# A change to a kernel

A Trainium2 kernel in raw Bass. Each change is traced through the code before it is run; then its result is given, and at the end why.

## The inputs

From the reference program:

~~~python
D_MODEL = 1024
BATCH = 1
SEQ = 256
DEPTH = 1
HEAD_DIM = 64
DSA_GROUPS = ((128, 1), (512, 4), (2048, 16))
DSA_HEADS_PER_GROUP = 4
DSA_HEADS = DSA_HEADS_PER_GROUP * len(DSA_GROUPS)
MOBA_HEADS = 8
MOBA_BLOCK = 256
MOBA_TOPK = 3
MOBA_Q_CHUNK = 64
D_FF = ((8 * D_MODEL // 3 + 127) // 128) * 128
DSA_WIDTH = DSA_HEADS * HEAD_DIM
MOBA_WIDTH = MOBA_HEADS * HEAD_DIM
DSA_OUT = DSA_HEADS_PER_GROUP * HEAD_DIM
IN_WIDTH = 3 * DSA_WIDTH + 3 * MOBA_WIDTH + 2 * D_MODEL
EPS = 1e-6
NEG = -1e30
f32 = jnp.float32
DEPTH_2 = 2
N_Q_A = 16
N_KV_A = 2
GROUP_A = N_Q_A // N_KV_A
WINDOW = 128
BLOCK = 128
N_H_B = 16
ROT_DIM = HEAD_DIM // 4
ROPE_THETA = 500000.0
D_FF_2 = -(-8 * D_MODEL // (3 * 256)) * 256
N_MIXERS = 2
N_A = (DEPTH_2 + 1) // 2
N_B = DEPTH_2 // 2
QKV_A = (N_Q_A + 2 * N_KV_A) * HEAD_DIM
QKV_B = 3 * N_H_B * HEAD_DIM
_drawn_inputs = setup_inputs
def setup_inputs(seed=0):
    out = dict(first_inputs(seed))
    for name, value in second_inputs(seed + 1).items():
        if name != "x":
            out[name + "_2"] = value
    return out
def setup_inputs(seed=0):
    import zlib
    import numpy as np
    out = dict(_drawn_inputs(seed))
    spreads = {}
    factors = {'norm_ffn1': 5.695,
     'norm_mix': 6.612,
     'norm_ffn2': 7.26,
     'norm_final': 2.768,
     'ada_b_2': 3.764,
     'norm1_g_2': 4.204,
     'q_norm_a_2': 8.0,
     'k_norm_a_2': 8.0,
     'sinks_a_2': 32.297,
     'norm2_g_2': 6.08}
    for name, (base, spread) in spreads.items():
        noise = np.random.default_rng([zlib.crc32(name.encode()), seed]).standard_normal(out[name].shape)
        drawn = base * np.exp(spread * noise) if base else spread * noise
        out[name] = __import__('jax').numpy.asarray(drawn.astype(out[name].dtype))
    for name, factor in factors.items():
        out[name] = (out[name] * factor).astype(out[name].dtype)
    return out
~~~

## The kernel

This version passes the check below. Parts that the changes do not touch are left out, as marked.

~~~python
from contextlib import ExitStack
import numpy as np
import concourse.bass as bass
from concourse import mybir
F32 = mybir.dt.float32
F32R = mybir.dt.float32r
I32 = mybir.dt.int32
ALU = mybir.AluOpType
ACT = mybir.ActivationFunctionType
AX = mybir.AxisListType
P = 128
T = 256
D = 1024
C = D // P
HD = 64
F = 2816
PAIRS = F // T
# ... lines 18 to 22 left out
HALF = D // 2
FFN_UNITS = 3 * PAIRS
SEG = 384
# ... lines 26 to 38 left out
def plan_slots():
# ... lines 40 to 44 left out
    slot, before, count = [], [], []
    for u in range(TOTAL):
# ... lines 47 to 50 left out
        elif name in ("qkv_b", "wo_b", "ffn3") or name == "ffn2" and i >= 1:
# ... lines 52 to 85 left out
ADA_FROM, ADA_PAIRS = 2, 8
MOD_JOBS = {}
for _q in range(ADA_PARTS):
    _f, _i = _q // 4, _q % 4
    for _half in range(2):
        MOD_JOBS[(PAIRS * _f + 4 + 2 * _i if _i < 3 else PAIRS * (_f + 1) + 2) + _half] = (_q, _half)
C_IDENT, C_ONES, C_TRI, C_INVF, C_EPS = 0, 128, 256, 384, 392
C_DIST = 396
N_DIST = 4
C_ALL = C_DIST + N_DIST * SEG
def constants():
# ... lines 97 to 107 left out
    for i, ok in enumerate(groups):
        out[:, C_DIST + i * SEG:C_DIST + (i + 1) * SEG] = np.where(ok, dist, BIG)
# ... lines 110 to 141 left out
def program(nc, inp, out):
    with ExitStack() as ctx:
# ... lines 144 to 151 left out
        x = sb("x", [P, 2, D])
        h_hi_t = sb("h_hi_t", [P, C, T], F32R)
        h_lo_t = sb("h_lo_t", [P, C, T], F32R)
        ada_raw = sb("ada_raw", [P, ADA_SLOTS, D])
        ada_acc = sb("ada_acc", [P, 2, D])
        gate = sb("gate", [P, 2, D])
        const = sb("const", [P, C_ALL])
# ... lines 159 to 170 left out
        ssq, std, rstd = sb("ssq", [P, 16]), sb("std", [P, 16]), sb("rstd", [P, 16])
        at = nc.sbuf_base
        at = (at + 31) // 32 * 32
        arena = sb("arena", [P, 4 + 46 * T + 4 * 3 * SEG])
        def overlay(name, first, shape, dt=F32):
            return nc.alloc_sbuf_tensor_at(name, shape, dt, offset=at + 4 * first)
        qkv = overlay("qkv", 0, [P, 46, T])
        soft = overlay("soft", 46 * T, [P, 3, 3, SEG])
        probT = overlay("probT", 46 * T + 9 * SEG, [P, 3, SEG])
        z_bufs = [overlay(f"z_buf{i}", (56 if i == 3 else 24 + 3 * i) * T, [P, 2, SEG]) for i in range(4)]
        sp_buf = overlay("sp_buf", 50 * T, [P, 2, 2, SEG])
        hid = overlay("hid", 0, [P, 2, 2, T])
        silu_g = overlay("silu_g", 4 * T, [P, 2, T])
        hid_hi = overlay("hid_hi", 6 * T, [P, 2, 2 * T], F32R)
        hid_lo = overlay("hid_lo", 10 * T, [P, 2, 2 * T], F32R)
        final_g = overlay("final_g", 14 * T, [P, D])
        raw_extra = [overlay(f"raw_extra{i}", (18 + 16 * i) * T, [P, UNIT]) for i in range(EXTRA)]
        lo_extra = [overlay(f"lo_extra{i}", (18 + 16 * i) * T, [P, UNIT], F32R) for i in range(EXTRA)]
        hi_extra = [overlay(f"hi_extra{i}", (26 + 16 * i) * T, [P, UNIT], F32R) for i in range(EXTRA)]
        junk = overlay("junk", 50 * T, [P, D])
        xn = overlay("xn", 56 * T, [P, 2, D])
        y_tok = overlay("y_tok", 0, [P, 2, 16, HD])
        q_turn = overlay("q_turn", 8 * T, [P, 8, T])
        k_turn = overlay("k_turn", 16 * T, [P, 2, T])
        q_tok = overlay("q_tok", 18 * T, [P, 2, 16, HD])
        k_tok = overlay("k_tok", 26 * T, [P, 2, 4, HD])
        qk_sq = overlay("qk_sq", 28 * T, [P, 2, 8, HD])
        rot = overlay("rot", 32 * T, [P, 2, 8, 16])
        soft_a = overlay("soft_a", 34 * T, [P, 4, 2, T])
        prob_a = overlay("prob_a", 42 * T, [P, 3, 4, P])
        v_one = overlay("v_one", 48 * T, [P, 2, 2, HD + 1])
        qk_sum = overlay("qk_sum", 54 * T, [P, 2, 18])
        qk_log = overlay("qk_log", 54 * T + 40, [P, 2, 18])
        qk_root = overlay("qk_root", 54 * T + 80, [P, 2, 18])
        q_scale = overlay("q_scale", 54 * T + 120, [P, 2, 16])
        top_neg = overlay("top_neg", 54 * T + 152, [P, 2, 16])
        sink_e = overlay("sink_e", 54 * T + 184, [P, 2, 16])
        below = overlay("below", 54 * T + 216, [P, 2, 16])
# ... lines 209 to 213 left out
        ident, ones = const[:, C_IDENT:C_IDENT + P], const[:, C_ONES:C_ONES + P]
        tri = const[:, C_TRI:C_TRI + P]
        eps = const[:, C_EPS:C_EPS + 1]
        def dist(i):
            return const[:, C_DIST + i * SEG:C_DIST + (i + 1) * SEG]
        def tok(t):
            return slice(t * P, (t + 1) * P)
        def half(h):
            return slice(h * HALF, (h + 1) * HALF)
# ... lines 223 to 230 left out
        cond_in, sinks_in, pos_in, final_in = sem("cond_in"), sem("sinks_in"), sem("pos_in"), sem("final_in")
# ... lines 232 to 251 left out
        S = {n: sem(f"st_{n}") for n in ("z", "zm", "abs", "e", "ln", "sp", "c", "ex", "a", "pv", "out")}
# ... lines 253 to 262 left out
        def hidT_count(f, p):
            return (PAIRS + 1) * f + p
# ... lines 265 to 268 left out
        def hid_count(f, p, t):
            first = {(0, 0): 0, (1, 0): 1, (0, 1): 2, (1, 1): 3} if f > 0 else {}
            return 2 * PAIRS * f + first.get((p, t), 2 * p + t) + 1
# ... lines 272 to 279 left out
        def ada_of_pair(g):
            f, p = g // PAIRS, g % PAIRS
            if f == 3 or not ADA_FROM <= p < ADA_FROM + ADA_PAIRS:
                return range(0)
            first = ADA_PER * (ADA_PAIRS * f + p - ADA_FROM)
            return range(first, first + ADA_PER)
        @block.sync
        def _(sp):
            def load(u):
                if u == 0:
                    for c in range(4):
                        sp.dma_start(raw[0][:, c * 512:(c + 1) * 512], inp["w"][0][:, c * 512:(c + 1) * 512]) \
                            .then_inc(first_loaded[c], 16)
                    return
                if u == BASE["ffn2"] + 1:
                    sp.wait_ge(G["turn"], 6)
                    sp.wait_ge(G["sum"], 6)
                elif u == BASE["ffn2"] + 2:
                    sp.wait_ge(G["pv"], 16)
                elif u == EXTRA_FIRST:
                    sp.wait_ge(h_lo, H_BASE["merged"] + 8)
                elif u == BASE["ffn3"] + 1:
                    sp.wait_ge(S["pv"], 8)
                wait(sp, unit_done, HELD[u] + 1)
                sp.dma_start(raw[SLOT[u]], inp["w"][u]).then_inc(w_loaded[SLOT[u]], 16)
            sp.dma_start(const[:, 0:P], inp["const"][:, 0:P]).then_inc(ident_in, 16)
            sp.dma_start(vecs[:, :], inp["vecs"]).then_inc(vec_loaded, 16)
            load(0)
            sp.dma_start(x[:, 1, :], inp["x"].rearrange("(t p) d -> p t d", p=P)[:, 1, :]).then_inc(x_loaded[1], 16)
            for u in range(1, TOTAL):
                if u == BASE["ffn1"] + 8:
                    sp.wait_ge(h_lo, H_BASE["merged"])
                    sp.dma_start(final_g[:, :], inp["final_g"].partition_broadcast(P)).then_inc(final_in, 16)
                    sp.wait_ge(A[0]["moved"], 8)
                    sp.dma_start(const[:, C_DIST:C_DIST + 2 * SEG], inp["masks"]).then_inc(mask2_in, 16)
                if u == BASE["ffn2"] + 8:
                    sp.wait_ge(x_new, X_BASE["wo_a"] + 4)
                    sp.dma_start(gate[:, 0, :], inp["ada_b"][1][2 * D:3 * D].partition_broadcast(P)) \
                        .then_inc(gate_in[0], 16)
                if u == BASE["ffn3"]:
                    sp.wait_ge(x_new, X_BASE["ffn2"] + 4)
                    sp.dma_start(gate[:, 1, :], inp["ada_b"][1][5 * D:6 * D].partition_broadcast(P)) \
                        .then_inc(gate_in[1], 16)
                load(u)
            for t in range(2):
                for h in range(2):
                    sp.wait_ge(x_new, X_BASE["ffn3"] + 2 * t + h + 1)
                    sp.dma_start(out[t * P:(t + 1) * P, half(h)], x[:, t, half(h)]).then_inc(stored, 16)
            sp.wait_ge(stored, 64)
        @block.gpsimd
        def _(pool):
            pool.memset(table[:, 0:1], 0.0).then_inc(zero_set, 1)
            pool.wait_ge(w_loaded[4], 16)
            for n in range(ADA_UNITS):
                q, k = n // C, n % C
                w = inp[f"ada_w_{q // 6}"].rearrange("(p k) n -> p k n", p=P)
                wait(pool, ada_used, n - ADA_SLOTS + 1)
                pool.dma_start(ada_raw[:, n % ADA_SLOTS, :], w[:, k, (q % 6) * D:(q % 6 + 1) * D]) \
                    .then_inc(ada_loaded[n % ADA_SLOTS], 16)
        @block.scalar
        def _(act):
            rows = inp["x"].rearrange("(t p) d -> p t d", p=P)
            act.dma_start(x[:, 0, :], rows[:, 0, :]).then_inc(x_loaded[0], 16)
            act.dma_start(const[:, P:C_DIST], inp["const"][:, P:C_DIST]).then_inc(const_in, 16)
            act.dma_start(cond[:, :], inp["c"].rearrange("(p k) -> p k", k=C)).then_inc(cond_in, 16)
            def late_inputs():
                act.dma_start(const[:, C_DIST:], inp["const"][:, C_DIST:]).then_inc(dist_in, 16)
                act.dma_start(sinks[:, :], inp["sinks"].partition_broadcast(P)).then_inc(sinks_in, 16)
                act.dma_start(pos_i[:, :], inp["positions"]).then_inc(pos_in, 16)
                for i, name in enumerate(("q_gain", "k_gain")):
                    act.dma_start(qk_gain[:, i, :], inp[name].partition_broadcast(P)).then_inc(sinks_in, 16)
                for i, q in enumerate(GATE):
                    act.dma_start(gate[:, i, :], inp["ada_b"][0][q * D:(q + 1) * D].partition_broadcast(P)) \
# ... lines 353 to 359 left out
            def load_table(function):
                tables.append(function)
                act.activation(table[:, len(tables):len(tables) + 1], table[:, 0:1], function)
# ... lines 363 to 369 left out
            def norm_root(n, t, squared=False):
                if not squared:
                    norm_square(n, t)
                i = ROOT[n, t]
                act.wait_ge(sq_ready, i + 1)
                act.activation(std[:, i:i + 1], ssq[:, i:i + 1], ACT.Sqrt, bias=eps, scale=1.0 / D) \
                    .then_inc(std_ready, 1)
            def two_squares(t):
                for n, ready, src in ((3, (x_new, X_BASE["ffn1"] + 2 * t + 2), x), (4, (x_gained, 2 * t + 2), xn)):
# ... lines 379 to 383 left out
            def two_roots(t):
                i = ROOT[3, t]
                act.wait_ge(sq_ready, i + 1)
                act.activation(std[:, i:i + 1], ssq[:, i:i + 1], ACT.Sqrt, bias=eps, scale=1.0 / D) \
                    .then_inc(std_ready, 1)
                act.wait_ge(both_sums, 3 * t + 3)
                i = ROOT[4, t]
                act.activation(std[:, i:i + 1], both[:, 2 + t:3 + t], ACT.Sqrt, scale=1.0 / D).then_inc(std_ready, 1)
            def norm_hi(n, t, h):
                for c in range(4 * h, 4 * h + 4):
# ... lines 394 to 398 left out
                    else:
                        act.wait_ge(h_mod, HM_BASE[n] + C * t + c + 1)
                        act.activation(h_hi_t[:, c, tok(t)], xn[:, t, c * P:(c + 1) * P], ACT.Copy).then_inc(h_hi, 1)
            def ffn(f, n, then):
                late = f < 2
                def silu(p, t):
                    if t == 0:
                        act.wait_ge(gu0_done, f * PAIRS + p + 1)
# ... lines 407 to 413 left out
                    act.activation(silu_g[:, t, :], ps[:, gu_bank(f, p, t), 0:T], ACT.Silu,
                                   scale=rstd[:, i:i + 1] if late else 1.0).then_inc(silu_done, 1)
# ... lines 416 to 429 left out
                if f == 0:
# ... lines 431 to 434 left out
                    act.activation(cond[:, :], cond[:, :], ACT.Silu).then_inc(cond_ready, 1)
# ... lines 436 to 450 left out
                    hi(u0 + 3 + AHEAD)
                    hi(u0 + 4 + AHEAD)
                for p in range(2, PAIRS - 1):
                    pair(p)
                    if f == 1 and p == 7:
                        sincos()
                p = PAIRS - 1
                end = u0 + FFN_UNITS
                hid_hi_of(p - 1, slice(0, 2 * T), hidT_count(f, p - 1) + 1)
                hi(end)
# ... lines 461 to 479 stand in the diff
                hid_hi_of(p, slice(T, 2 * T), hidT_count(f, p) + 2)
                if then == 4:
                    norm_hi(4, 0, 0)
                if then is not None:
                    norm_hi(then, 0, 1)
                hi(end + 3)
                if then is not None and then != 4:
                    norm_root(then, 1)
            def rows_then(stage, n):
                u0 = BASE[stage]
                load_table(ACT.Sqrt)
                hi(u0 + AHEAD)
                hi(u0 + 1 + AHEAD)
                norm_root(n, 0)
# ... lines 494 to 501 left out
                norm_root(n, 1)
                load_table(ACT.Silu)
# ... lines 504 to 528 left out
            def attention(k, jobs):
                a = A[k]
                def exps(j):
# ... lines 532 to 535 left out
                    if joint:
                        act.activation(soft[:, b, 0:n, 0:P], soft[:, b, 0:n, 0:P], ACT.Exp, bias=stat[:, b, 4:5],
                                       scale=0.125, accum_out=stat[:, b, 8:9])
                        act.activation(soft[:, b, 0:n, P:SEG], soft[:, b, 0:n, P:SEG], ACT.Exp, bias=stat[:, b, 6:7],
                                       scale=0.125, accum_out=stat[:, b, 10:11]).then_inc(a["exp"], 1)
                        return
                    for s in range(n):
                        act.activation(soft[:, b, s, 0:P], soft[:, b, s, 0:P], ACT.Exp, bias=stat[:, b, 4 + s:5 + s],
                                       scale=0.125, accum_out=stat[:, b, 8 + s:9 + s])
                        i = act.activation(soft[:, b, s, P:SEG], soft[:, b, s, P:SEG], ACT.Exp,
# ... lines 546 to 548 left out
                def copy_probs(j):
# ... lines 550 to 552 left out
                    act.activation(probT[:, 0:n, :], ps[:, TURNED:TURNED + n, 0:SEG], ACT.Copy) \
# ... lines 554 to 568 left out
            def stick():
                act.preload_act_table_set("natural_log_exp_and_others")
                def log_sum(j, part):
# ... lines 572 to 576 left out
                    elif part == 1:
# ... lines 578 to 666 left out
                load_table(ACT.Sqrt)
# ... lines 668 to 672 left out
                norm_root(7, 0)
# ... lines 674 to 676 left out
                norm_root(7, 1)
                load_table(ACT.Silu)
# ... lines 679 to 684 left out
            def gqa():
                u0, v0 = BASE["qkv_a"], BASE["wo_a"]
                def squares(e):
                    t, o = PREPS[e]
                    last = 0 if o is None else 2 * o + 2
# ... lines 690 to 694 left out
                    if o is None:
# ... lines 696 to 702 left out
                def roots(e):
                    t, o = PREPS[e]
                    s = slice(16, 18) if o is None else slice(8 * o, 8 * o + 8)
# ... lines 706 to 710 left out
                def copy_turned(e):
                    t, o = PREPS[e]
                    act.wait_ge(G["turn"], e + 1)
                    dst = k_turn[:, :, tok(t)] if o is None else q_turn[:, 4 * o:4 * o + 4, tok(t)]
                    n = 2 if o is None else 4
# ... lines 716 to 743 left out
                two_roots(1)
# ... lines 745 to 804 left out
                load_table(ACT.Sqrt)
                copy_probs(14)
                y_hi(2)
                norm_root(5, 0)
# ... lines 809 to 814 left out
                norm_root(5, 1)
                load_table(ACT.Silu)
            act.wait_ge(zero_set, 1)
            load_table(ACT.Sqrt)
# ... lines 819 to 835 left out
            norm_root(0, 0, True)
            norm_root(0, 1, True)
            load_table(ACT.Silu)
# ... lines 839 to 877 left out
        def _(dve):
# ... lines 879 to 885 left out
            def ada(n):
                q, k = n // C, n % C
                dve.wait_ge(ada_loaded[n % ADA_SLOTS], 16 * (n // ADA_SLOTS + 1))
                acc = ada_acc[:, q % 2, :]
                if k == 0:
                    if q >= 2:
                        dve.wait_ge(mod_ps, 2 * (q - 1))
                    V.tensor_scalar(acc, ada_raw[:, n % ADA_SLOTS, :], cond[:, 0:1], None, ALU.mult) \
                        .then_inc(ada_used, 1)
                else:
                    dve.wait_ge(ada_used, n)
                    V.scalar_tensor_tensor(acc, ada_raw[:, n % ADA_SLOTS, :], cond[:, k:k + 1], acc, ALU.mult,
                                           ALU.add).then_inc(ada_used, 1)
            def mod_job(q, h):
# ... lines 900 to 902 left out
                if kind in GATE:
                    i = GATE.index(kind)
                    dve.wait_ge(gate_in[i], 16 * (layer + 1))
                    V.tensor_tensor(gate[:, i, half(h)], gate[:, i, half(h)], ps[:, 3, :], ALU.add) \
# ... lines 907 to 914 left out
                if kind in SCALE and h == 1:
                    which = SCALE.index(kind)
                    dve.wait_ge(mod_bias, 8 * layer + 4 * which + 4)
                    V.scalar_tensor_tensor(mod_g[:, layer, which, :], mod[:, layer, 8 * kind:8 * kind + 8], 1.0,
                                           vec_t[:, 32 + 8 * layer + 16 * which:40 + 8 * layer + 16 * which], ALU.add,
                                           ALU.mult).then_inc(modg_done, 1)
            def add_to_x(stage, t, h, factor=None, gated=None):
# ... lines 922 to 926 left out
                dst, src = x[:, t, half(h)], ps[:, 4 + 2 * t + h, :]
                if gated is not None:
                    i, count = gated
                    V.tensor_tensor(xn[:, t, half(h)], src, gate[:, i, half(h)], ALU.mult).then_inc(x_mul, 1)
                    dve.wait_ge(x_mul, 4 * count + 2 * t + h + 1)
                    V.tensor_tensor(dst, dst, xn[:, t, half(h)], ALU.add).then_inc(x_new, 1)
                elif factor is not None:
                    V.scalar_tensor_tensor(dst, src, factor, dst, ALU.mult, ALU.add).then_inc(x_new, 1)
                else:
                    V.tensor_tensor(dst, dst, src, ALU.add).then_inc(x_new, 1)
            def norm_rstd(n, t):
                i = ROOT[n, t]
                dve.wait_ge(std_ready, i + 1)
                V.reciprocal(rstd[:, i:i + 1], std[:, i:i + 1]).then_inc(rstd_ready, 1)
                if n in LATE:
                    return
                dve.wait_ge(rstd_ready, i + 1)
                for h in range(2):
                    V.tensor_scalar(xn[:, t, half(h)], x[:, t, half(h)], rstd[:, i:i + 1], None, ALU.mult) \
                        .then_inc(xn_ready, 1)
            def gain_x(t, h):
                if t == 0 and h == 0:
                    dve.wait_ge(final_in, 16)
                dve.wait_ge(x_new, X_BASE["ffn1"] + 2 * t + h + 1)
                V.tensor_tensor(xn[:, t, half(h)], x[:, t, half(h)], final_g[:, half(h)], ALU.mult) \
                    .then_inc(x_gained, 1)
            def both_rstd(t):
                i, k = ROOT[3, t], ROOT[4, t]
                dve.wait_ge(sq_ready, i + 1)
                V.tensor_scalar(both[:, t:t + 1], ssq[:, i:i + 1], EPS, D * EPS * EPS, ALU.mult, ALU.add) \
                    .then_inc(both_sums, 1)
                dve.wait_ge(both_sums, 3 * t + 1)
                dve.wait_ge(sq_ready, k + 1)
                V.tensor_tensor(both[:, 2 + t:3 + t], both[:, t:t + 1], ssq[:, k:k + 1], ALU.add).then_inc(both_sums, 2)
                dve.wait_ge(std_ready, k + 1)
                V.reciprocal(rstd[:, i:i + 1], std[:, i:i + 1]).then_inc(rstd_ready, 1)
                V.reciprocal(rstd[:, k:k + 1], std[:, k:k + 1]).then_inc(rstd_ready, 1)
                dve.wait_ge(rstd_ready, k + 1)
                dve.wait_ge(x_gained, 2 * t + 2)
                for h in range(2):
                    V.tensor_scalar(xn[:, t, half(h)], xn[:, t, half(h)], rstd[:, k:k + 1], None, ALU.mult) \
                        .then_inc(xn_ready, 1)
            def finish_x(t, h):
                i = ROOT[3, t]
                V.scalar_tensor_tensor(x[:, t, half(h)], x[:, t, half(h)], rstd[:, i:i + 1], final_g[:, half(h)],
                                       ALU.mult, ALU.mult).then_inc(x_final, 1)
            shifted = {4: (mod_g[:, 0, 0, :], mod[:, 0, 0:8]), 5: (mod_g[:, 0, 1, :], mod[:, 0, 24:32]),
                       6: (mod_g[:, 1, 0, :], mod[:, 1, 0:8]), 7: (mod_g[:, 1, 1, :], mod[:, 1, 24:32])}
            def turned_x(t, h, c):
                return ps[:, 4 + 2 * t + h, (c % 4) * P:(c % 4 + 1) * P]
            def norm_mul(n, t, h):
                gain, shift = shifted[n]
                dve.wait_ge(tx_done, TX_BASE[n] + 2 * t + h + 1)
                for c in range(4 * h, 4 * h + 4):
                    V.tensor_scalar(xn[:, t, c * P:(c + 1) * P], turned_x(t, h, c), gain[:, c:c + 1], shift[:, c:c + 1],
                                    ALU.mult, ALU.add).then_inc(h_mod, 1)
            def norm_sub(n, t, h):
                for c in range(4 * h, 4 * h + 4):
                    dve.wait_ge(h_hi, h_count(n, t, c))
                    V.tensor_tensor(h_lo_t[:, c, tok(t)], xn[:, t, c * P:(c + 1) * P],
                                    h_hi_t[:, c, tok(t)].bitcast(F32), ALU.subtract).then_inc(h_lo, 1)
            def norm_lo(n, t, h):
# ... lines 989 to 993 left out
                for c in range(4 * h, 4 * h + 4):
                    V.scalar_tensor_tensor(h_lo_t[:, c, tok(t)], turned_x(t, h, c), vec_t[:, 8 * n + c:8 * n + c + 1],
                                           h_hi_t[:, c, tok(t)].bitcast(F32), ALU.mult, ALU.subtract) \
                        .then_inc(h_lo, 1)
            def ffn(f, n, then, factor=None, gated=None):
                late = f < 2
                def hidden(p, t):
                    i = ROOT[2 * f, t] if late else 0
                    if t == 0:
                        dve.wait_ge(gu0_done, f * PAIRS + p + 1)
# ... lines 1004 to 1009 left out
                    if late:
                        V.scalar_tensor_tensor(hid[:, p % 2, t, :], up, rstd[:, i:i + 1], silu_g[:, t, :],
                                               ALU.mult, ALU.mult).then_inc(hid_done, 1)
                    else:
                        V.tensor_tensor(hid[:, p % 2, t, :], silu_g[:, t, :], up, ALU.mult).then_inc(hid_done, 1)
# ... lines 1015 to 1018 left out
                def modulation(p):
                    if f * PAIRS + p in MOD_JOBS:
                        mod_job(*MOD_JOBS[f * PAIRS + p])
                def pair(p):
                    ug, ud = ffn_gate(f, p), ffn_down(f, p - 1)
                    units = ada_of_pair(f * PAIRS + p)
                    if p > 0:
                        hid_lo_of(p - 1, slice(0, 2 * T), hidT_count(f, p - 1) + 1)
                    lo(ug + AHEAD)
                    hidden(p, 0)
                    hidden(p, 1)
                    for k in units[0:2]:
                        ada(k)
                    lo(ug + 1 + AHEAD)
                    for k in units[2:3]:
# ... lines 1034 to 1041 stand in the diff
                        add_to_x(f"ffn{f}", t, h, factor, gated)
                u0 = BASE[f"ffn{f}"]
                if f == 0:
                    hidden(0, 0)
                    hidden(0, 1)
                    lo(3)
                    dve.wait_ge(cond_ready, 1)
                    lo(4)
                    lo(5)
                    pair(1)
# ... lines 1052 to 1061 left out
                    hidden(1, 1)
                    lo(u0 + 3 + AHEAD)
                    lo(u0 + 4 + AHEAD)
                for p in range(2, PAIRS - 1):
                    pair(p)
                    if f == 1 and p == 5:
                        angles()
                p = PAIRS - 1
                end = u0 + FFN_UNITS
                hid_lo_of(p - 1, slice(0, 2 * T), hidT_count(f, p - 1) + 1)
# ... lines 1072 to 1077 stand in the diff
                if then is not None and then not in UNSHIFTED:
                    dve.wait_ge(modg_done, {4: 1, 6: 3}[then])
                if then == 4:
# ... lines 1081 to 1090 stand in the diff
                    lo(end + 2)
                if then is not None and then != 4:
                    norm_rstd(then, 0)
                    hidden(p, 1)
                    norm_lo(then, 0, 0)
                elif then is None:
# ... lines 1097 to 1102 stand in the diff
                    norm_lo(then, 0, 1)
                if then == 4:
                    for h in range(2):
                        add_to_x("ffn1", 1, h, factor, gated)
                        gain_x(1, h)
                else:
                    add(1)
                lo(end + 3)
                if then is not None and then != 4:
                    norm_rstd(then, 1)
            def rows_then(stage, n, gated=None):
# ... lines 1114 to 1116 left out
                if gated is not None:
# ... lines 1118 to 1133 left out
            def split_lo(name, src, n, tiles=None):
                for c in range(n) if tiles is None else tiles:
# ... lines 1136 to 1139 left out
            def attention(k, jobs):
                a = A[k]
                def front(j):
# ... lines 1143 to 1146 left out
                    for s in range(n):
                        i = V.scalar_tensor_tensor(soft[:, b, s, :], dist(segs[s][6]), segs[s][7],
                                                   ps[:, SCORES + s, 0:SEG],
                                                   ALU.mult, ALU.add)
                    i.then_inc(a["moved"], 1)
                    dve.wait_ge(a["moved"], j + 1)
                    if joint:
                        V.tensor_reduce(stat[:, b, 0:1], soft[:, b, 0:n, 0:P], AX.XY, ALU.max)
                        V.tensor_reduce(stat[:, b, 2:3], soft[:, b, 0:n, P:SEG], AX.XY, ALU.max).then_inc(a["max"], 1)
                        dve.wait_ge(a["max"], j + 1)
                        V.tensor_scalar(stat[:, b, 4:7:2], stat[:, b, 0:3:2], -0.125, None, ALU.mult) \
# ... lines 1158 to 1160 left out
                    V.tensor_reduce(stat[:, b, 2:4], soft[:, b, 0:2, P:SEG], AX.X, ALU.max).then_inc(a["max"], 1)
                    dve.wait_ge(a["max"], j + 1)
                    V.tensor_scalar(stat[:, b, 4:8], stat[:, b, 0:4], -0.125, None, ALU.mult).then_inc(a["nmax"], 1)
                def back(j):
# ... lines 1165 to 1170 left out
                    if joint:
                        V.tensor_scalar(soft[:, b, 0:n, 0:P], soft[:, b, 0:n, 0:P], stat[:, b, 0:1], None, ALU.mult)
                        V.tensor_scalar(soft[:, b, 0:n, P:SEG], soft[:, b, 0:n, P:SEG], stat[:, b, 2:3], None,
                                        ALU.mult).then_inc(a["probs"], 1)
                        return
                    for s in range(n):
                        V.tensor_scalar(soft[:, b, s, 0:P], soft[:, b, s, 0:P], stat[:, b, s:s + 1], None, ALU.mult)
                        i = V.tensor_scalar(soft[:, b, s, P:SEG], soft[:, b, s, P:SEG], stat[:, b, 2 + s:3 + s], None,
                                            ALU.mult)
                    i.then_inc(a["probs"], 1)
                return front, back
            def merge():
                def gated(b, first, bank, s):
                    g = qkv[:, first + 2 * b:first + 2 * b + 2, :]
                    V.tensor_tensor(g, g, ps[:, bank + b, :].rearrange("p (c n) -> p c n", c=2), ALU.mult) \
# ... lines 1186 to 1212 left out
            def angles():
# ... lines 1214 to 1226 left out
                inv = const[:, C_INVF:C_INVF + 8]
                V.tensor_scalar(rope[:, 2, 0, :], inv, rope[:, 5, 0, 0:1], None, ALU.mult)
                chain(V.tensor_scalar(rope[:, 2, 1, :], inv, rope[:, 5, 1, 0:1], None, ALU.mult))
                chain(V.tensor_scalar(rope[:, 3, :], rope[:, 2, :], float(1.0 / TWO_PI), magic, ALU.mult, ALU.add))
                chain(V.tensor_scalar(rope[:, 5, :], rope[:, 3, :], -magic, None, ALU.add))
                chain(V.scalar_tensor_tensor(rope[:, 2, :], rope[:, 5, :], -c1, rope[:, 2, :], ALU.mult, ALU.add))
                V.scalar_tensor_tensor(rope[:, 4, :], rope[:, 5, :], -c2, rope[:, 2, :], ALU.mult, ALU.add) \
                    .then_inc(rope_s, 1)
                dve.wait_ge(rope_s, 1)
                V.scalar_tensor_tensor(rope[:, 2, :], rope[:, 5, :], -c3, rope[:, 4, :], ALU.mult, ALU.add) \
                    .then_inc(rope_s, 1)
                dve.wait_ge(rope_s, 2)
                half = 3.1415925
                chain(V.tensor_scalar(rope[:, 3, :], rope[:, 2, :], half, -half, ALU.min, ALU.max))
                V.tensor_scalar(rope[:, 5, :], rope[:, 3, :], -1.0, None, ALU.mult).then_inc(rope_s, 1)
# ... lines 1242 to 1244 left out
                chain(V.tensor_scalar(rope[:, 4, :], rope[:, 2, :], -1.0, float(np.pi / 2), ALU.mult, ALU.add))
            def gqa():
                u0, v0 = BASE["qkv_a"], BASE["wo_a"]
                spins = [0]
                def spin(tile, heads, t):
# ... lines 1250 to 1253 left out
                    V.tensor_tensor(rot[:, 0, 0:heads, :], tile[:, :, 0:16], cos, ALU.mult)
                    V.tensor_tensor(rot[:, 1, 0:heads, 0:8], tile[:, :, 8:16], sin[0], ALU.mult)
                    V.tensor_tensor(rot[:, 1, 0:heads, 8:16], tile[:, :, 0:8], sin[1], ALU.mult).then_inc(G["spun"], 1)
                    dve.wait_ge(G["spun"], k + 1)
                    return V.tensor_tensor(tile[:, :, 0:16], rot[:, 0, 0:heads, :], rot[:, 1, 0:heads, :], ALU.add)
                def sums(e):
                    t, o = PREPS[e]
                    dve.wait_ge(G["square"], e + 1)
                    if o is None:
# ... lines 1263 to 1266 left out
                def keys(e):
# ... lines 1268 to 1270 left out
                    for kv in range(2):
                        i = V.scalar_tensor_tensor(k_tok[:, t, 2 * kv, :], ps[:, 3 * t, kv * HD:(kv + 1) * HD],
                                                   qk_root[:, t, 16 + kv:17 + kv], qk_gain[:, 1, :], ALU.mult, ALU.mult)
# ... lines 1274 to 1278 left out
                def queries(e):
# ... lines 1280 to 1282 left out
                    V.tensor_tensor(q_tok[:, t, heads, :], ps[:, 1 + 3 * t + o, :].rearrange("p (h d) -> p h d", h=8),
                                    qk_gain[:, 0:1, :].broadcast_to([P, 8, HD]), ALU.mult).then_inc(G["gained"], 1)
                    dve.wait_ge(G["gained"], e + 1)
                    spin(q_tok[:, t, heads, :], 8, t).then_inc(G["tok"], 1)
                def scales(e):
# ... lines 1288 to 1290 left out
                    V.tensor_scalar(q_scale[:, t, heads], qk_root[:, t, heads], -0.125, None, ALU.mult) \
                        .then_inc(G["scaled"], 1)
                def front(i):
# ... lines 1294 to 1298 left out
                    mask = dist(0)[:, 0:P] if t == 0 else dist(0)[:, P:SEG]
# ... lines 1300 to 1310 left out
                def normalise(k):
# ... lines 1312 to 1320 left out
                    V.tensor_tensor(y_tok[:, t, quad, :], pv[:, :, 0:HD],
                                    sink_e[:, t, quad].unsqueeze(2).broadcast_to([P, 4, HD]), ALU.mult) \
                        .then_inc(G["y"], 1)
                def y_lo(k):
                    t, o = k // 2, k % 2
                    dve.wait_ge(h_hi, H_BASE["y2"] + k + 1)
                    V.tensor_tensor(h_lo_t[:, 4 * o:4 * o + 4, tok(t)], ps[:, 0, :].rearrange("p (m n) -> p m n", m=4),
                                    h_hi_t[:, 4 * o:4 * o + 4, tok(t)].bitcast(F32), ALU.subtract).then_inc(h_lo, 1)
                V.memset(v_one[:, :, :, HD:HD + 1], 1.0).then_inc(G["ones"], 1)
                both_rstd(1)
                sums(0)
# ... lines 1332 to 1343 stand in the diff
                scales(1)
# ... lines 1345 to 1350 stand in the diff
                front(2)
                front(3)
                lo(v0)
                front(4)
                front(5)
                queries(4)
                normalise(0)
                sums(4)
                lo(v0 + 1)
                normalise(1)
# ... lines 1361 to 1403 left out
            def stick():
                mask = dist(1)
                def masked(j):
                    dve.wait_ge(S["z"], j + 1)
                    wait(dve, S["pv"], j - 3)
                    for s in range(2):
                        i = V.scalar_tensor_tensor(z_bufs[j % 4][:, s, :], ps[:, s, 0:SEG], 0.125, mask,
                                                   ALU.mult, ALU.add)
                    i.then_inc(S["zm"], 1)
                def softplus(j):
                    dve.wait_ge(S["ln"], j + 1)
                    V.scalar_tensor_tensor(sp_buf[:, j % 2], z_bufs[j % 4][:, :, :], 0.0, sp_buf[:, j % 2],
                                           ALU.max, ALU.add).then_inc(S["sp"], 1)
                def exponent(j):
                    dve.wait_ge(S["c"], j + 1)
                    z = z_bufs[j % 4][:, :, :]
                    V.tensor_tensor(z, z, ps[:, 2:4, 0:SEG], ALU.subtract).then_inc(S["ex"], 1)
# ... lines 1421 to 1520 left out
            V.tensor_scalar(sinks_neg[:, :], sinks[:, :], -1.0, None, ALU.mult)
# ... lines 1522 to 1527 left out
        def _(pe):
# ... lines 1529 to 1549 left out
            def rows_unit(u, bank, x_hi, x_lo, first, last):
                pe.wait_ge(lo_ready, u + 1)
                for k in range(2):
                    for n in range(C):
                        i = three(ps[:, bank + n // 2, (n % 2) * T:(n % 2 + 1) * T], SLOT[u],
                                  slice(k * D + n * P, k * D + n * P + P), x_hi(k), x_lo(k),
                                  first and k == 0 and n % 2 == 0, last and k == 1)
                i.then_inc(unit_done, 1)
            def turn_x(n, t):
                if n == 0:
                    pe.wait_ge(x_loaded[t], 16)
                elif n in LATE:
                    pe.wait_ge(x_new, X_BASE[X_BEFORE_NORM[n]] + 2 * t + 2)
                src = x if n in LATE else xn
# ... lines 1564 to 1570 left out
            def wide_rows(units, t, h, x_hi, x_lo, k_of, first, last):
                for j, u in enumerate(units):
                    for k in range(2):
                        i = three_wide(ps[:, 4 + 2 * t + h, :], x_hi(k_of[j] + k, t), x_lo(k_of[j] + k, t), SLOT[u],
                                       slice(k * D + h * HALF, k * D + (h + 1) * HALF), first and j == 0 and k == 0,
                                       last and j == len(units) - 1 and k == 1)
# ... lines 1577 to 1585 left out
            def value_pass(stage, n):
                for t in range(2):
                    for g in range(2):
                        for part in range(2):
# ... lines 1590 to 1594 left out
                            for c in range(4 * part, 4 * part + 4):
                                if g == 0:
                                    pe.wait_ge(h_lo, h_count(n, t, c))
                                i = three_wide(ps[:, 2 * t + g, :], h_hi_t[:, c, tok(t)], h_lo_t[:, c, tok(t)], SLOT[u],
                                               slice((c % 4) * HALF, (c % 4 + 1) * HALF), c == 0, c == C - 1)
                            if t == 1:
                                i.then_inc(unit_done, 1)
                            elif part == 1:
                                i.then_inc(value_done, 1)
            def ffn(f, n, then):
                u0 = BASE[f"ffn{f}"]
                def gate_up(p, part, t, chunks=(0, 1, 2, 3)):
# ... lines 1607 to 1610 left out
                    if part == 0 and before is not None:
# ... lines 1612 to 1621 left out
                    elif part == 1:
                        i.then_inc(gu0_done, 1)
                def turn_hid(p, tiles):
                    if p == PAIRS - 1 or p == 0:
# ... lines 1626 to 1645 left out
                def mod_job(p):
                    if f * PAIRS + p not in MOD_JOBS:
                        return
                    q, h = MOD_JOBS[f * PAIRS + p]
                    pe.wait_ge(ada_used, C * (q + 1))
                    wait(pe, mod_read, 2 * q + h)
                    if q % 6 in GATE:
                        TE.matmul(ps[:, 3, :], ones, ada_acc[:, q % 2, half(h)], start=True, stop=True) \
                            .then_inc(mod_ps, 1)
                        return
                    for k in range(4):
                        m = TE.transpose(ps[:, 3, k * P:(k + 1) * P],
                                         ada_acc[:, q % 2, h * HALF + k * P:h * HALF + (k + 1) * P], ident)
# ... lines 1659 to 1683 left out
                for p in range(2, PAIRS - 1):
# ... lines 1685 to 1691 left out
                p = PAIRS - 1
# ... lines 1693 to 1705 left out
                if then is not None and then != 4:
                    turn_x(then, 0)
# ... lines 1708 to 1710 left out
                if then == 4:
                    turn_x(then, 0)
# ... lines 1713 to 1715 left out
            def rows_parts(stage, name, then):
# ... lines 1717 to 1719 left out
                def rows(t, j, h):
# ... lines 1721 to 1729 left out
                    elif t == 1 and h == 1:
                        i.then_inc(unit_done, 1)
                def second_half():
                    for j in range(4):
                        if j == 2:
                            turn_x(then, 0)
# ... lines 1736 to 1738 left out
            def rows_stage(stage, name, then):
                rows, second_half = rows_parts(stage, name, then)
# ... lines 1741 to 1744 left out
            def attention(k, jobs):
                a = A[k]
                def scores(j):
# ... lines 1748 to 1752 left out
                    for s, (q, kt, _, rows_, _, _, _, _) in enumerate(jobs[j][1]):
                        m = TE.matmul(ps[:, SCORES + s, P:SEG], qkv[rows_, q, P:T], qkv[rows_, kt, :], start=True,
# ... lines 1755 to 1765 left out
                def pv(j):
# ... lines 1767 to 1770 left out
                    if joint:
                        for s, seg in enumerate(segs):
# ... lines 1773 to 1775 left out
                            m = TE.matmul(ps[:, bank, P:T], qkv[:, v, P:T], probT[:, s, T:SEG], start=False,
                                          stop=s == len(segs) - 1, skip_group_check=True)
                    else:
# ... lines 1779 to 1781 left out
                        for s, (_, _, v, _, _, rows_, _, _) in enumerate(segs):
                            m = TE.matmul(ps[rows_, bank, P:T], qkv[:, v, P + s * HD:P + (s + 1) * HD],
                                          probT[:, s, T:SEG], start=False, stop=True, skip_group_check=True)
# ... lines 1785 to 1793 left out
            def gqa():
                u0 = BASE["qkv_a"]
                wo, _ = rows_parts("wo_a", "y2", 5)
                def unit(j, t, half):
                    u = u0 + j
                    if t == 0 and half == 0:
                        pe.wait_ge(lo_ready, u + 1)
                    if j == 0:
                        for c in range(4 * half, 4 * half + 4):
# ... lines 1803 to 1805 left out
                    else:
                        for k in (2 * half, 2 * half + 1):
                            c = 4 * ((j - 1) % 2) + k
                            i = three_wide(ps[:, 3 * t + 1 + (j - 1) // 2, :], h_hi_t[:, c, tok(t)],
                                           h_lo_t[:, c, tok(t)], SLOT[u], slice(k * HALF, (k + 1) * HALF),
                                           c == 0, c == C - 1)
                    if half == 1:
                        i.then_inc(unit_done if t == 1 else G["unit0"], 1)
                def turn_qk(e):
# ... lines 1815 to 1818 left out
                    if o is None:
# ... lines 1820 to 1965 left out
            def stick():
                def z(j):
# ... lines 1968 to 1973 left out
                    for s in range(2):
                        r = head_rows(s)
                        m = TE.matmul(ps[:, s, T:SEG], qkv[r, 8 + j, P:T], qkv[r, j, P:T], start=True, stop=True,
                                      skip_group_check=True)
                    m.then_inc(S["z"], 1)
                def c(j):
                    pe.wait_ge(S["sp"], j + 1)
                    wait(pe, S["ex"], j)
                    for s in range(2):
                        sp0, sp1 = sp_buf[:, j % 2, s, 0:T], sp_buf[:, j % 2, s, T:SEG]
                        TE.matmul(ps[:, 2 + s, 0:T], tri, sp0, start=True, stop=False, skip_group_check=True)
                        TE.matmul(ps[:, 2 + s, P:T], ones, sp1, start=False, stop=True, skip_group_check=True)
                        m = TE.matmul(ps[:, 2 + s, T:SEG], tri, sp1, start=False, stop=True, skip_group_check=True)
                    m.then_inc(S["c"], 1)
                def pv(j):
# ... lines 1989 to 1994 left out
                    for s in range(2):
                        r = head_rows(s)
                        m = TE.matmul(ps[r, 6, P:T], qkv[:, 16 + j, P + s * HD:P + (s + 1) * HD],
                                      z_bufs[j % 4][:, s, T:SEG], start=False, stop=True, skip_group_check=True)
                    m.then_inc(S["pv"], 1)
                wo, _ = rows_parts("wo_b", "y3", 7)
                def unit(n, part=None):
                    if part != 1 and n >= PASS + 2:
                        pe.wait_ge(proj_out, 23 + n - 1)
                    pair_unit(BASE["qkv_b"] + n, 4 + n % 2, (0, 1) if part is None else (part,))
# ... lines 2005 to 2075 left out
            for j in range(3):
# ... lines 2077 to 2086 left out
                for b in range(4):
                    for k in range(2):
                        for n in (2 * b, 2 * b + 1):
                            i = three(ps[:, b, (n % 2) * T:(n % 2 + 1) * T], SLOT[u],
                                      slice(k * D + n * P, k * D + n * P + P), h_hi_t[:, y_tile(6, first + k), :],
# ... lines 2092 to 2099 left out
def kernel(**inputs):
    import concourse.bacc as _bacc
    from concourse.bass_utils import run_bass_kernel_spmd as _run
    def arr(name, i=None):
        a = np.asarray(inputs[name])
        return np.ascontiguousarray(a if i is None else a[i])
# ... lines 2106 to 2108 left out
    def rows(name, i=0):
        w = arr(name, i)
        return w.reshape(w.shape[0] // T, 2, P, D).transpose(0, 2, 1, 3).reshape(-1, P, UNIT)
    def gate_up(gate, up, i):
        two = np.stack([arr(gate, i).reshape(2, 4, P, PAIRS, T), arr(up, i).reshape(2, 4, P, PAIRS, T)], 4)
        return two.transpose(3, 0, 2, 1, 4, 5).reshape(PAIRS, 2, P, UNIT)
    def ffn(gate, up, down, i):
        gu, d = gate_up(gate, up, i), rows(down, i)
        parts = [gu[0]]
        for p in range(1, PAIRS):
            parts += [gu[p], d[p - 1:p]]
        return np.concatenate(parts + [d[PAIRS - 1:]])
    def wide(units):
        two = units.reshape(-1, 2, P, C, T).transpose(0, 2, 3, 1, 4).reshape(-1, P, 2, UNIT)
# ... lines 2123 to 2136 left out
    arrays = {"x": arr("x", 0), "c": arr("c_2", 0), "positions": np.ascontiguousarray(arr("positions_2", 0).reshape(2, P).T),
              "ada_b": arr("ada_b_2"),
              "sinks": arr("sinks_a_2", 0), "q_gain": arr("q_norm_a_2", 0), "k_gain": arr("k_norm_a_2", 0),
              "final_g": arr("norm_final"), "w": w,
              "vecs": np.ascontiguousarray(vecs.T), "ada_w_0": arr("ada_w_2", 0), "ada_w_1": arr("ada_w_2", 1)}
    arrays["const"], arrays["masks"] = constants()
    nc = _bacc.Bacc("TRN2", target_bir_lowering=False, num_devices=1)
    inp = {name: nc.dram_tensor(f"in_{name}", a.shape, mybir.dt.from_np(a.dtype), kind="ExternalInput").ap()
           for name, a in arrays.items()}
    out = nc.dram_tensor("out_x", (T, D), F32, kind="ExternalOutput").ap()
    program(nc, inp, out)
    r = _run(nc, [{f"in_{name}": a for name, a in arrays.items()}], core_ids=[0])
    return r.results[0]["out_x"].reshape(1, T, D)
~~~

## The check

Each version is built for the chip and then run in the instruction-level simulator with its race detector on. The run must end, and the outputs must be finite and agree with the reference within bounds. A version can fail by a data race, a semaphore race, a deadlock, NaN or inf, wrong values, a read of memory that it has not written, or a refusal by the build. The simulator fills memory that was never written with NaN and refuses most reads of bytes that still belong to an earlier tile. The race detector takes semaphore waits and drains, with what follows from them, as order. Queue order serves between TensorE's matmuls and transposes, except in the row-tile case below; on another engine it does not order a compute instruction's write after an earlier compute instruction's read, whatever the distance. It also counts as data races, when nothing orders them, two engines on one PSUM bank and 32-partition quadrant, reads included; two matmuls from different row tiles of one tiling mode into one bank and quadrant; and two Pool instructions in which different Q7 cores both read or both write the same 16 partitions, the cores being counted from each operand's start partition. A wait on an engine's compute instruction covers its earlier compute instructions. Most reads of SBUF or PSUM bytes last written under another tensor's name are refused, padding included.

## Change 1, to the kernel above

~~~diff
--- before.py
+++ after.py
@@ -461,19 +461,19 @@
                 silu(p, 0)
                 hid_hi_of(p, slice(0, T), hidT_count(f, p) + 1)
                 hi(end + 1)
-                if then is not None:
+                if then is not None and then != 4:
                     load_table(ACT.Sqrt)
                 hi(end + 2)
+                if then is not None and then != 4:
+                    norm_root(then, 0)
+                    load_table(ACT.Silu)
                 if then == 4:
                     two_squares(0)
-                    two_roots(0)
-                elif then is not None:
-                    norm_root(then, 0)
-                if then is not None:
-                    load_table(ACT.Silu)
                 silu(p, 1)
                 if then is not None:
                     load_table(ACT.Sqrt)
+                if then == 4:
+                    two_roots(0)
                 if then is not None and then != 4:
                     norm_hi(then, 0, 0)
                 act.wait_ge(hidlo_done, hidT_count(f, p) + 1)
@@ -1034,8 +1034,9 @@
                         ada(k)
                     if p > 0:
                         lo(ud + AHEAD)
-                    for k in units[3:4]:
-                        ada(k)
+                    if p < ADA_FROM + ADA_PAIRS - 1:
+                        for k in units[3:4]:
+                            ada(k)
                     modulation(p)
                 def add(t):
                     for h in range(2):
@@ -1072,6 +1073,8 @@
                 lo(end)
                 hidden(p, 0)
                 hid_lo_of(p, slice(0, T), hidT_count(f, p) + 1)
+                for k in ada_of_pair(f * PAIRS + ADA_FROM + ADA_PAIRS - 1)[3:4]:
+                    ada(k)
                 lo(end + 1)
                 if gated is not None:
                     dve.wait_ge(mod_read, 2 * (6 * (f - 2) + GATE[1]) + 2)
@@ -1081,10 +1084,9 @@
                     for h in range(2):
                         add_to_x("ffn1", 0, h, factor, gated)
                         gain_x(0, h)
-                    both_rstd(0)
                     lo(end + 2)
                     hidden(p, 1)
-                    finish_x(0, 0)
+                    both_rstd(0)
                 else:
                     add(0)
                 if then is not None and then != 4:
@@ -1097,6 +1099,7 @@
                     hidden(p, 1)
                 hid_lo_of(p, slice(T, 2 * T), hidT_count(f, p) + 2)
                 if then == 4:
+                    finish_x(0, 0)
                     finish_x(0, 1)
                     norm_lo(4, 0, 0)
                 if then is not None:
@@ -1332,12 +1335,11 @@
                 lo(u0 + 4)
                 norm_mul(4, 1, 0)
                 norm_mul(4, 1, 1)
-                finish_x(1, 0)
-                finish_x(1, 1)
                 dve.wait_ge(rope_a, 4)
                 keys(0)
                 norm_sub(4, 1, 0)
                 norm_sub(4, 1, 1)
+                finish_x(1, 0)
                 sums(1)
                 queries(1)
                 sums(2)
@@ -1345,6 +1347,7 @@
                 queries(2)
                 sums(3)
                 scales(2)
+                finish_x(1, 1)
                 front(0)
                 front(1)
                 keys(3)
~~~

### Trace

1. The hunks in order.
- ScalarE `ffn` tail: for `then == 4`, `two_roots(0)` moves after `silu(p, 1)` and a Sqrt table load, and one table pair goes. It touches std, both, `std_ready`.
- VectorE `pair`: the fourth `ada(k)` is skipped when p = 9. It touches ada_acc, `ada_used`.
- VectorE tail: that `ada` is issued after `hid_lo_of(p, slice(0, T))`.
- VectorE tail, `then == 4`: `both_rstd(0)` moves behind `hidden(p, 1)`, in the place of `finish_x(0, 0)`. It touches both, rstd, xn.
- `finish_x(0, 0)` moves behind the second `hid_lo_of`. It touches x, final_g, `x_final`.
- `gqa`: `finish_x(1, 0)` goes from before `keys(0)` to after `norm_sub(4, 1, 1)`.
- `gqa`: `finish_x(1, 1)` goes to after `scales(2)`, before `front(0)`.

2. Can the ScalarE move close a cycle with VectorE? ScalarE now issues `hi(end + 2)`, `two_squares(0)`, `silu(10, 1)`, Sqrt load, `two_roots(0)`. VectorE issues the adds and gains, `lo(end + 2)`, `hidden(10, 1)`, `both_rstd(0)`. `hidden(10, 1)` needs silu, which is ahead of the roots. `two_roots(0)` waits for `both_sums` 3 at t = 0, from increments of 1 and 2 in `both_rstd(0)`. `both_rstd(0)` needs the squares, also ahead, and then `std_ready` from the two roots. No step waits on something behind it. The later `hid_hi_of` on ScalarE and `hid_lo_of` on VectorE both follow this exchange, so the cycle does not appear.

3. Do counts stay exact? `std_ready` still rises ROOT[3,0] then ROOT[4,0]; nothing else that raises it stands in the moved stretch. The active table at `silu(10, 1)` is the Silu one of the FFN, because the first Sqrt load is now skipped for `then == 4`. At the roots it is Sqrt. The counts agree.

4. Do the moved `ada` calls reach their matmul in time? F / T gives PAIRS = 11. Eight pairs, 2 to 9, take four units each when C = 8 and four parts per FFN fill 32 units. For f = 0 the moved unit is n = 31, q = 3, k = 7. `MOD_JOBS` places q = 3 at pairs 11 + 2 = 13 and 14, in the next FFN. The job at pair 9 is q = 2, whose `pe.wait_ge(ada_used, 24)` is met by n = 23. For f = 1 the unit is n = 63, q = 7, with its job at pairs 24 and 25; f = 2 is n = 95 with its job at pairs 35 and 36. For f = 3 `range(0)` results, so nothing is issued. VectorE order over n is preserved, and `dve.wait_ge(ada_used, n)` reads the count of the preceding unit. This move is sound.

5. Does `finish_x(0, 0)` overwrite x while ScalarE squares it? `both_rstd(0)` waits `sq_ready` for the ROOT[3,0] square before its first operation, and `finish_x(0, 0)` comes later on the same queue. It also follows `dve.wait_ge(rstd_ready, k + 1)`, so rstd[i] has landed. The write to x is ordered.

6. Where do the bytes of `final_g` lie? `overlay("final_g", 14 * T, [P, D])` covers floats 3584 to 4608, that is 14T to 18T. `q_turn` at 8T with eight tiles of T ends at 16T, so its tiles 6 and 7 lie on `final_g[:, 0:512]`. `k_turn` at 16T with two tiles ends at 18T and lies exactly on `final_g[:, 512:1024]`. So the last reads of `final_g` must finish before the turned copies are written.

7. Is `finish_x(1, 0)` still early enough? It reads 14T to 16T. `copy_turned` with o = 1 writes `q_turn[:, 4:8, tok(t)]`; on the order of calls that is e = 2 for t = 0. Its transpose needs `queries(2)`, whose `G["tok"]` increment is behind `finish_x(1, 0)` on VectorE. A wait on a later VectorE compute instruction covers the earlier ones. `copy_turned(0)` writes only 16T to 18T and `copy_turned(1)` only 8T to 12T. This half stays ordered.

8. Is `finish_x(1, 1)` early enough? It reads `final_g[:, 512:1024]`, floats 16T to 18T, and stands after `keys(0)`, `queries(1)`, `queries(2)`, `sums(3)` and `scales(2)`. `keys(0)` shows e = 0 to be the key preparation of t = 0, so `copy_turned(0)` has `dst = k_turn[:, :, tok(0)]` and waits `act.wait_ge(G["turn"], 1)`. The transpose for turn 0 needs only what `keys(0)` made. Before the change both `finish_x(1, h)` preceded `keys(0)`, which carried the order through the transpose to ScalarE. Now nothing printed holds `copy_turned(0)` behind the read.

9. Which access comes first? The ScalarE call order in `gqa` is left out. `sums(3)` waits `G["square"]` 4, and that square is of the t = 1 keys, whose projection needs the t = 1 `h_lo_t` that `norm_sub(4, 1, ...)` makes after `keys(0)`. Meanwhile the t = 0 key transpose is ready after `keys(0)`. So the copy of the t = 0 keys has the whole stretch of two query preparations and a further projection to run, and most likely stands ahead of square 3 or root 2 on ScalarE. If so, a semaphore chain even places the copy before `finish_x(1, 1)`. The read then meets 128 of every 256 floats last written under `k_turn`, in place of the final gain.

10. Could the read instead come first? Then ScalarE's write would be unordered against it, and the outcome would be a data race. The Trainium skill's architecture overview says engines run in parallel and meet only through semaphores, so no queue order closes this. A certain pass would need a wait inside an unseen line that the old order never required.

11. Weighing: the FFN tail and `ada` moves close. The late read of `final_g` at 16T to 18T fails either as a read of another tensor's bytes or as a race. Timing and the wait chain of `sums(3)` favour the first, with the race as the alternative. The forecast is a refused read in `finish_x(1, 1)`.

Verdict before the run: it reads memory that it has not written, or goes out of bounds (chance of passing: 7 in 100).

### Result

The version read memory that it had not written, or went out of bounds.

~~~text
RuntimeError: Attempt to read data for sbuf tensor final_g_62 (id: 45) accessed memory that's potentially conflicting with
  - k_turn_73 (line 176, 
~~~

## Trying a fix

Steps 8 and 9 found it: `final_g_62` is read by the late `finish_x(1, 1)`, and `k_turn_73` is the turned-key copy on 16T to 18T. The message stops after "line 176". The read must precede `keys(0)`; `finish_x(1, 0)` reads 14T to 16T and can stay late.

~~~diff
--- before.py
+++ after.py
@@ -1336,4 +1336,5 @@
                 norm_mul(4, 1, 0)
                 norm_mul(4, 1, 1)
+                finish_x(1, 1)
                 dve.wait_ge(rope_a, 4)
                 keys(0)
@@ -1348,5 +1349,4 @@
                 sums(3)
                 scales(2)
-                finish_x(1, 1)
                 front(0)
                 front(1)
~~~

The turned-key copy again depends, through its transpose, on `keys(0)`, which now follows the read of 16T to 18T. `finish_x(1, 0)` still precedes `queries(2)`, before the copy onto 14T to 16T. The t = 1 halves now raise `x_final` in swapped order; an unseen waiter could mind, though the later `wo_a` additions likely follow both through attention. A hidden fault in the FFN tail is the other risk, and a pass is favoured. Chance of passing: 86 in 100.

The patched version passed the check.

The run confirms the order for both halves in the simulator; the patched version was not run on a chip. It cures the fault, at the price of the late place of `finish_x(1, 1)`; `finish_x(1, 0)` keeps its own. "The read must precede `keys(0)`" is too strong: order before the copy, or bytes not shared with `k_turn`, would do. That `finish_x(1, 0)` can stay late rests on the left-out `PREPS`, and that the transposes wait for `keys(0)` and `queries(2)` rests on left-out lines of `turn_qk`.

## Why change 1 failed

The deciding rule is the check's: most reads of SBUF or PSUM bytes last written under another tensor's name are refused, and this one was. Before the change, ScalarE's copy into `k_turn[:, :, tok(0)]` waited on `G["turn"]`, and that transpose needed `keys(0)`, queued behind both t = 1 reads. A chip could be harmed too: the code shares the addresses, and a copy that lands before the read puts turned keys in place of part of the gain (not run).

The trace in hindsight. The forecast was right. Step 8 decided it, on the addresses from step 6. The left-out ScalarE order of `gqa` made steps 9 and 10 a weighing of likelihoods; the result settles that doubt in favour of step 9, since a refused read means that the copy came before it in the run. Step 7 took e = 2 as the t = 0, o = 1 preparation from call order, as `PREPS` is left out; the patched version leaves `finish_x(1, 0)` where the change put it and passes, which agrees with that step.

To carry over. When a compute instruction's read of an overlaid tensor is moved later on its queue, list every tensor that shares its bytes and check that every later write to the shared bytes still waits, directly or through other waits, on that read or on a compute instruction or a drain issued after it on the same engine. Do it separately for each part of the tensor that is read at its own place.
